# A change to a kernel

A Trainium2 kernel in raw Bass. Each change is traced through the code before it is run; then its result is given, and at the end why.

## The inputs

From the reference program:

~~~python
D_MODEL = 1024
BATCH = 1
SEQ = 512
DEPTH = 2
N_MEM = 256
HEAD_DIM = 64
ROPE_DIM = HEAD_DIM // 4
ROPE_THETA = 500000.0
RMS_EPS = 1e-6
N_TOK_HEADS = 12
N_MEM_HEADS = 4
MIX_WIDTH = (N_TOK_HEADS + N_MEM_HEADS) * HEAD_DIM
MEM_Q = N_MEM_HEADS * HEAD_DIM
D_FF = ((8 * D_MODEL // 3 + 255) // 256) * 256
Q_BLOCK = 128
DSA_KV_RANK = 128
DSA_NOPE = HEAD_DIM - ROPE_DIM
IDX_HEADS = 8
IDX_DIM = 64
DSA_TOPK_MAX = 256
DSA_COLS = [N_TOK_HEADS * HEAD_DIM, DSA_KV_RANK, ROPE_DIM,
            IDX_HEADS * IDX_DIM, IDX_DIM, IDX_HEADS, MEM_Q]
NSA_GROUPS = 2
NSA_HPG = N_TOK_HEADS // NSA_GROUPS
CMP_LEN = 32
CMP_STRIDE = 16
CMP_HIDDEN = 128
SLC_LEN = 64
SLC_TOP_MAX = 16
WIN = 512
NSA_Q_BLOCK = 64
FORCE_SCORE = 1e9
NSA_KV = NSA_GROUPS * HEAD_DIM
NSA_COLS = [N_TOK_HEADS * HEAD_DIM, NSA_KV, NSA_KV, NSA_KV, NSA_KV, NSA_KV, NSA_KV,
            N_TOK_HEADS * 3, MEM_Q]
N_A = (DEPTH + 1) // 2
N_B = DEPTH // 2
N_MIXERS = 2
N_GLA_LAYERS = (DEPTH + 1) // 2
def setup_inputs(seed=0):
    out = dict(first_inputs(seed))
    for name, value in second_inputs(seed + 1).items():
        if name != "x":
            out[name + "_2"] = value
    return out
def setup_inputs(seed=0):
    import zlib
    import numpy as np
    out = dict(_drawn_inputs(seed))
    spreads = {}
    factors = {'mem_norm': 8.0,
     'dsa_ckv_norm': 4.453,
     'nsa_cmp_pos_k': 64.0,
     'gla_b_gate_up_2': 8.0,
     'swa_sinks_2': 8.0,
     'ffn_norm': 3.913,
     'nsa_cmp_pos_v': 5.606,
     'nsa_cmp_k_w1': 4.038,
     'nsa_cmp_k_w2': 3.84}
    for name, (base, spread) in spreads.items():
        noise = np.random.default_rng([zlib.crc32(name.encode()), seed]).standard_normal(out[name].shape)
        drawn = base * np.exp(spread * noise) if base else spread * noise
        out[name] = __import__('jax').numpy.asarray(drawn.astype(out[name].dtype))
    for name, factor in factors.items():
        out[name] = (out[name] * factor).astype(out[name].dtype)
    return out
~~~

## The kernel

This version passes the check below. Parts that the changes do not touch are left out, as marked.

~~~python
from contextlib import ExitStack
import numpy as np
import concourse.bass as bass
from concourse import mybir
F32 = mybir.dt.float32
F32R = mybir.dt.float32r
BF16 = mybir.dt.bfloat16
I32 = mybir.dt.int32
ALU = mybir.AluOpType
ACT = mybir.ActivationFunctionType
AX = mybir.AxisListType
P = 128
SEQ, D, N_MEM, DEPTH = 512, 1024, 256, 2
KT = D // P
TT = SEQ // P
HD, ROPE = 64, 16
# ... lines 17 to 21 left out
N_CMP = (SEQ - 32) // 16 + 1
# ... lines 23 to 79 left out
JOB, CHUNK, SMALL = {}, {}, {}
_chunks = _small = 0
for _n, (_name, _c) in enumerate(JOBS):
    JOB[_name], CHUNK[_name], SMALL[_name] = _n, _chunks, _small
# ... lines 84 to 103 left out
UNITS = [("dsa", 48), ("mem0", 16), ("nsa0", 54), ("nsa1", 54), ("mem1", 16), ("swa0", 32), ("swa1", 32)]
UNIT0 = {n: sum(c for _, c in UNITS[:k]) for k, (n, _) in enumerate(UNITS)}
STAGED = {"dsa": 0, "mem0": 12, "nsa0": 16, "nsa1": 22, "mem1": 28, "swa0": 32, "swa1": 40}
PER_PAIR = {n: 18 if n.startswith("nsa") else 8 for n, _ in UNITS}
STREAMS = [[("dsa", 6, 0), ("mem0", 1, 0), ("mem0", 1, 1)],
           [("nsa0", 3, 0), ("nsa1", 3, 0), ("mem1", 1, 0), ("mem1", 1, 1)],
           [("swa0", 4, 0), ("swa1", 4, 0)]]
def attention_unit(kind, u):
    if kind.startswith("nsa"):
        hh, r = divmod(u, 9)
        return (hh, (r - 1) // 2, 1 + (r - 1) % 2) if r else (hh, 0, 0)
    return u // 4, u % 4, 1
def compressed(kind, u):
    return kind.startswith("nsa") and u % 9 == 0
def slot_of(kind, u):
    return u % (9 if kind.startswith("nsa") else 8)
# ... lines 120 to 125 stand in the diff
        per = PER_PAIR[kind]
        follow = passes[n + 1] if n + 1 < len(passes) else None
        if n == 0:
            begin(lambda u: (kind, pair, u, 0))
        if pairs > 1:
            with eng.Fori(0, pairs - 1) as i:
                pair_of_heads(per, lambda u: (kind, pair, u, i) if u < per else (kind, pair, u - per, i + 1))
        def at(u):
            if u < per:
                return kind, pair, u, pairs - 1
            return (follow[0], follow[2], u - per, 0) if follow else None
# ... lines 137 to 145 left out
def program(nc, A):
    with ExitStack() as ctx:
        def sb(name, shape, dt=F32, where=ctx):
            return where.enter_context(nc.sbuf_tensor(name, shape, dt))
        def sem(name):
            return ctx.enter_context(nc.semaphore(name))
# ... lines 152 to 186 left out
            act_hi = sb("act_hi", [P, FT, SEQ], F32R, s)
            act_lo = sb("act_lo", [P, FT, SEQ], F32R, s)
        with ExitStack() as s:
            q1 = sb("q1", [P, 6, SEQ], where=s)
            qmem1 = sb("qmem1", [P, 2, SEQ], where=s)
# ... lines 192 to 198 stand in the diff
            c_scale = sb("c_scale", [P, TT, 1], where=s)
            cmp_hk = sb("cmp_hk", [P, 2 * N_CMP], where=s)
            with ExitStack() as s2:
                cmp_hv = sb("cmp_hv", [P, 2, TT, 32], where=s2)
            nsa_mask = sb("nsa_mask", [P, SEQ], BF16, s)
# ... lines 204 to 212 left out
            with ExitStack() as s2:
                cmp_w1 = [sb(f"cmp_w1{c}", [P, CMP_PAIRS, P], where=s2) for c in "kv"]
                cmp_x = [sb(f"cmp_x{c}", [P, CMP_PAIRS, 2, N_CMP], where=s2) for c in "kv"]
            q_nsa = sb("q_nsa", [P, TOK_HEADS, SEQ], F32R, s)
            rstd_nsa = sb("rstd_nsa", [P, SEQ], where=s)
# ... lines 218 to 277 left out
        masks_b = sb("masks_b", [P, 2 * P + TT * 32], BF16)
        ident_b = sb("ident_b", [P, P], BF16)
# ... lines 280 to 300 left out
        q_plain, q_pos0 = diag, spare
        bank = [ctx.enter_context(nc.psum_tensor(f"bank{b}", [P, SEQ], F32)) for b in range(8)]
        score_bank, probT_bank, o_bank = bank[2:4] + bank[0:2], bank[4:6], bank[6:8]
# ... lines 304 to 324 left out
        evacuated = [sem(f"evacuated{b}") for b in range(2)]
# ... lines 326 to 337 left out
        ckv_normed, roped = sem("ckv_normed"), sem("roped")
# ... lines 339 to 341 left out
        q_staged, pos0_staged = sem("q_staged"), sem("pos0_staged")
        q_rounded, q_split, k_rounded, k_split = sem("q_rounded"), sem("q_split"), sem("k_rounded"), sem("k_split")
        scores_ready, max_ready, probs_ready = sem("scores_ready"), sem("max_ready"), sem("probs_ready")
# ... lines 345 to 366 left out
        def wait_evacuated(eng, name, later=0):
            n = JOB[name]
            eng.wait_ge(evacuated[n % 2], n // 2 + 1 + later)
# ... lines 370 to 375 left out
        def of(name):
            return bank[JOB[name] % 2]
# ... lines 378 to 407 left out
        def both_groups(raw, hi):
            for g in range(2):
                rows, others = slice(HD * g, HD * g + HD), slice(HD - HD * g, P - HD * g)
                for to in (rows, others):
                    yield raw[rows, :], hi[rows, g, :], hi[to, g, :], (to, g)
        def both_heads(kind, j, tile):
            q = split_queries(kind)[0]
            for hh in range(2):
                rows, others = slice(HD * hh, HD * hh + HD), slice(HD - HD * hh, P - HD * hh)
# ... lines 417 to 419 left out
        def _(sp):
            def load(t, per=0, i=0):
                if per or t >= RAW:
                    sp.wait_ge(lo_ready, t - RAW + 1 + per * i)
                src = A["weights"][t] if not per else \
                    A["weights"][bass.ds(i * per + t, 1)].rearrange("a p n -> p (a n)")
                sp.dma_start(w_raw[:, t % RAW, :], src).then_inc(raw_loaded[t % RAW], 16)
# ... lines 427 to 430 left out
            for dst, src in ((ident[:, :], A["ident"]), (masks[:, :], A["masks"]), (perm[:, :], A["perm"]), (rope_c[:, :], A["rope_c"]),
                             (rope_s[:, :], A["rope_s"])):
                sp.dma_start(dst, src).then_inc(consts_in, 16)
            load(2)
            sp.dma_start(memx[:, :, :], A["memT"]).then_inc(mem_in, 16)
            for dst, src in ((w_uk[:, :], A["w_uk"]), (w_uv[:, :], A["w_uv"]), (sinks[:, :], A["sinks"])):
                sp.dma_start(dst, src).then_inc(consts_in, 16)
# ... lines 438 to 445 left out
        def _(pool):
# ... lines 447 to 461 left out
            def stage(hh, kind, pair, u, i):
                rows = slice(HD * hh, HD * hh + HD)
                before = STAGED[kind] + 2 * pair + hh + 2 * i
                if not isinstance(before, int) or before:
                    pool.wait_ge(q_staged, before)
                if kind.startswith("mem"):
                    wait_evacuated(pool, f"q{kind}.{pair}")
# ... lines 469 to 478 stand in the diff
            def attention_begin(at):
                for hh in range(2):
                    stage(hh, *at(0))
            def add_sink(kind, pair, u, i):
                head, four = heads_before(kind, u), slice(slot_of(kind, u), slot_of(kind, u) + TT)
                pool.wait_ge(sink_ready, head + 1 + 2 * i)
                nc.gpsimd.tensor_tensor(oscale[:, four], psum_p[:, four], sinkexp[:, four], ALU.add).then_inc(sum_ready, 1)
            def pair_of_heads(per, at):
                for hh in range(2):
                    half = range(hh * per // 2, (hh + 1) * per // 2)
                    if at(0)[0].startswith("swa"):
                        add_sink(*at(half[0]))
                    if at(per):
                        kind, pair, u, i = at(half[-1])
                        pool.wait_ge(scores_ready, UNIT0[kind] + pair * per + u + 1 + per * i)
                        stage(hh, *at(per))
# ... lines 495 to 550 left out
        def _(pe):
            def bank_free(n, per=0, i=0):
                if per or n >= 2:
                    pe.wait_ge(evacuated[n % 2], n // 2 + per // 2 * i)
# ... lines 555 to 564 left out
            def filler(n, out):
                for _ in range(n):
                    nc.tensor.matmul(out[:, 0:3 * P], ident_b[:, :], masks_b[:, :], start=True, stop=True)
# ... lines 568 to 621 left out
            def sum_of(job, sources, n=SEQ, inverse=True, fill=0):
# ... lines 623 to 628 left out
                if inverse:
                    filler(fill, bank[4])
                    inverse_roots(job, n)
            def spread(out, by_token, tiles=TT):
                for a in range(tiles):
                    r = nc.tensor.matmul(out[:, a * P:(a + 1) * P], by_token[:, a:a + 1].to_broadcast([P, P]), ident[:, :], start=True, stop=True)
# ... lines 635 to 640 left out
            def sum_squares(name, n=SEQ):
                post = name in SUMMED
                if post:
                    filler(11, bank[4])
# ... lines 645 to 669 left out
            def scores(kind, pair, u, i):
                hh, qt, br = attention_unit(kind, u)
                per, o, l = PER_PAIR[kind], HD * hh, int(kind[3]) if kind[3:] else 0
                g = UNIT0[kind] + pair * per + u
                out = score_bank[bank_of(kind, u)]
                if u % (per // 2) == 0:
# ... lines 676 to 685 stand in the diff
                n = len(kts) * P
                if kind.startswith("mem"):
                    nc.tensor.matmul(out[:, 0:n], q_plain[o:o + HD, qt * P:(qt + 1) * P], k_mem[o:o + HD, l, pair, :],
                                     start=True, stop=True).then_inc(scores_ready, 1)
                    return
                q = staged(kind)[:, hh, qt * P:(qt + 1) * P]
                if kind == "dsa":
                    ks = [k[:, 0:n] for k in k_dsa]
                elif kind.startswith("swa"):
                    ks = [k[:, l, kts[0] * P:(qt + 1) * P] for k in k_swa]
                else:
                    ks = [k[:, 2 * (br - 1) + l, 0:n] for k in k_nsa]
                for part, k in enumerate(ks):
                    r = nc.tensor.matmul(out[:, 0:n], q, k, start=part == 0, stop=part == 1)
                r.then_inc(scores_ready, 1)
            def transposes(kind, pair, u, i):
                _, qt, br = attention_unit(kind, u)
                per = PER_PAIR[kind]
                g = UNIT0[kind] + pair * per + u
                pe.wait_ge(probs_ready, g + 3 + per * i)
                pe.wait_ge(probT_ready[g % 2], g // 2 + 1 + per // 2 * i)
                for n in range(1 if compressed(kind, u) else len(key_tiles(kind, qt, br))):
                    r = nc.tensor.transpose(probT_bank[g % 2][:, n * P:(n + 1) * P], prob[:, g % 2, n * P:(n + 1) * P], ident[:, :])
                r.then_inc(transposed, 1)
            def values(kind, pair, u, i):
                hh, qt, br = attention_unit(kind, u)
# ... lines 712 to 718 left out
                if compressed(kind, u):
# ... lines 720 to 723 left out
                for n, kt in enumerate(kts):
                    if kind == "dsa":
                        v = dsa_v[:, kt, :]
                    elif kind.startswith("mem"):
                        v = v_mem[:, l, kt, (2 * pair + hh) * HD:(2 * pair + hh + 1) * HD]
                    elif kind.startswith("swa"):
                        v = sv[:, kt, l * HD:(l + 1) * HD]
                    else:
                        v = v_nsa[:, kt, (br - 1) * P + l * HD:(br - 1) * P + (l + 1) * HD]
# ... lines 733 to 738 stand in the diff
                    scores(*at(u))
                filler({"dsa": 0, "nsa0": 3, "swa0": 13}[at(0)[0]], o_bank[1])
                for u in range(2):
                    transposes(*at(u))
# ... lines 743 to 749 left out
            def concat(prefix, kind, units):
                o_tok = output_of(kind)
                pe.wait_ge(o_done, 2 + units)
                for j in range(KT):
                    name = f"{prefix}.{j}"
                    if j >= 2:
                        filler(2, bank[2])
# ... lines 757 to 760 left out
            def up(prefix, tiles, norm):
                n0, t0 = JOB[f"{prefix}.0"], CHUNK[f"{prefix}.0"]
                def products(u, i=0):
                    bank_free(n0 + u, 4, i)
                    chunk_ready(t0 + u, 4, i)
                    out = bank[(n0 + u) % 2][:, :]
# ... lines 767 to 776 left out
            def up_late(prefix, tiles, norm):
                n0, t0 = JOB[f"{prefix}.0"], CHUNK[f"{prefix}.0"]
                def tile(u, i=0):
                    bank_free(n0 + u, 4, i)
                    chunk_ready(t0 + u, 4, i)
                    return bank[(n0 + u) % 2][:, :]
# ... lines 783 to 812 left out
            pe.sem_inc(transposed, 2)
            pe.sem_inc(pv_done, 2)
# ... lines 815 to 841 left out
            pe.wait_ge(roped, 1)
            to_tokens("widx", kx)
            turn("qidx3")
            def first_index_scores():
                pe.wait_ge(roped, 5)
                pe.wait_ge(kidx_copied, 1)
                index_scores(1)
            def scores_after_filler():
                filler(14, index_bank(4))
# ... lines 851 to 874 left out
            column_tile("q0.0")
            column_tile("q0.1")
            pe.wait_ge(idx_relu, 3 * IDX_HEADS)
            for j in range(2, 6):
                turn(f"q0.{j - 2}")
# ... lines 880 to 889 stand in the diff
                for name in ("q0.5", "qmem0.1"):
                    wait_evacuated(pe, name)
            attention_stream(pe, STREAMS[0], lambda at: attention_begin(at, banks_free), pair_of_heads)
            for l in range(DEPTH):
                if l == 1:
                    def hidden(c, name):
                        bank_free(JOB[name])
                        pe.wait_ge(cmp_built, 4 * (c + 1))
                        for p_ in range(CMP_PAIRS):
                            r = nc.tensor.matmul(of(name)[:, 0:2 * N_CMP], cmp_w1[c][:, p_, :],
# ... lines 900 to 908 left out
                    column_tile("q1.0")
                    rope("ks")
                    column_tile("q1.1")
                    hidden(0, "cmp_hk")
                    rope("kw")
                    column_tile("q1.2")
                    hidden(1, "cmp_hv")
                    column_tile("q1.3")
                    bank_free(JOB["cmp_k"])
                    wait_evacuated(pe, "cmp_hk")
                    nc.tensor.matmul(of("cmp_k")[:, 0:2 * N_CMP], cmp_w2k[:, :], cmp_hk[:, :], start=True, stop=True).then_inc(small_done, 1)
# ... lines 920 to 925 left out
                    rope("q1.0")
                    column_tile("q1.4")
                    rope("q1.1")
                    column_tile("q1.5")
                    rope("q1.2")
                    token_tiles("vsw.a", 0, (0, 1))
                    rope("q1.3")
                    token_tiles("vsw.b", 2, (2, 3))
                    rope("q1.4")
# ... lines 935 to 939 left out
                    pe.wait_ge(roped, len(ROPES))
# ... lines 941 to 943 left out
                    def banks_free():
                        for name in ("gatesT", "qmem1.1"):
                            wait_evacuated(pe, name)
# ... lines 947 to 1044 left out
            for l in range(DEPTH):
                if l == 1:
# ... lines 1047 to 1056 left out
                    def banks_free():
                        for j in (KT - 2, KT - 1):
                            wait_evacuated(pe, f"sq{j}")
# ... lines 1060 to 1071 left out
        def _(act):
            following = [0]
            def split(t, per=0, i=0):
# ... lines 1075 to 1077 left out
                nc.scalar.activation(w_hi[:, t % RING, :], w_raw[:, t % RAW, :], ACT.Copy).then_inc(hi_ready, 1)
# ... lines 1079 to 1082 left out
            def product(name, c=None):
                n = dict(JOBS)[name]
                if n:
                    split_ahead(CHUNK[name] + n - 1)
                wait_product(act, name)
            def move(name, out, src=None, func=ACT.Copy, **how):
                product(name)
                nc.scalar.activation(out, of(name)[:, 0:SEQ] if src is None else src, func, **how).then_inc(evacuated[JOB[name] % 2], 1)
            def square(k, name, src, n=SEQ, ready=None, later=0):
# ... lines 1092 to 1094 left out
                nc.scalar.activation(square_of(name, k, n), src, ACT.Square).then_inc(sq_done, 1)
            def deviation(job, n=SEQ, scale=1.0):
# ... lines 1097 to 1101 left out
                nc.scalar.activation(root[:, 0:n // P], of(job)[:, 0:n // P], ACT.Sqrt, scale=scale, bias=eps[:, 0:1]).then_inc(evacuated[JOB[job] % 2], 1)
# ... lines 1103 to 1110 left out
            def move_now(name, out, src=None, **how):
                wait_product(act, name)
                nc.scalar.activation(out, of(name)[:, 0:SEQ] if src is None else src, ACT.Copy, **how).then_inc(evacuated[JOB[name] % 2], 1)
# ... lines 1114 to 1141 left out
            def round_queries(kind, j, tile):
                for part, hi, _ in both_heads(kind, j, tile):
                    nc.scalar.activation(hi, part, ACT.Copy).then_inc(q_rounded, 1)
            def round_keys(raw, hi):
                for part, _, to, _ in both_groups(raw, hi):
                    nc.scalar.activation(to, part, ACT.Copy).then_inc(k_rounded, 1)
# ... lines 1148 to 1163 left out
            def move_transposed(kind, pair, u, i):
# ... lines 1165 to 1169 left out
                nc.scalar.activation(probT[:, g % 2, 0:n], probT_bank[g % 2][:, 0:n], ACT.Copy).then_inc(probT_ready[g % 2], 1)
# ... lines 1171 to 1182 left out
            def concat(prefix, n):
                hi, _ = concat_of(n)
                for j in range(KT):
                    name = f"{prefix}.{j}"
                    product(name)
                    nc.scalar.activation(hi[:, j, :], of(name)[:, :], ACT.Copy).then_inc(cat_rounded, 1)
# ... lines 1189 to 1197 left out
            def up_gated(l):
                t0 = CHUNK[f"up{l}.0"]
                def body(i, ahead):
                    for f in range(2):
# ... lines 1202 to 1207 left out
                        nc.scalar.activation(act_hi[:, bass.ds(2 * i + f, 1), :].rearrange("p a n -> p (a n)"), tmp[:, f, :], ACT.Copy).then_inc(act_rounded, 1)
                loop(t0, FT // 2, 4, body)
            def up_relu(l, half):
                t0, n0 = CHUNK[f"mup{l}{half}.0"], JOB[f"mup{l}{half}.0"]
                c0 = 2 * FT + HALF_FT * (2 * l + half)
                def body(i, ahead):
                    for f in range(4):
# ... lines 1215 to 1217 left out
                        nc.scalar.activation(sq[:, f % 2, :], bank[(n0 + f) % 2][:, :], ACT.Relu).then_inc(relu_done, 1)
                        act.wait_ge(act_made, c0 + f + 1 + 4 * i)
                        nc.scalar.activation(mact_hi[:, bass.ds(4 * i + f, 1), :].rearrange("p a n -> p (a n)"), tmp[:, f % 2, :], ACT.Copy).then_inc(act_rounded, 1)
                loop(t0, HALF_FT // 4, 4, body)
            def down(prefix, per_tile, step, name, src):
                t0, n0 = CHUNK[f"{prefix}.0"], JOB[f"{prefix}.0"]
                def body(i, ahead):
                    for j in range(step):
                        for c in range(per_tile):
                            ahead(j * per_tile + c)
                        act.wait_ge(evacuated[(n0 + j) % 2], (n0 + j) // 2 + 1 + step // 2 * i)
# ... lines 1229 to 1235 left out
                        if name == "final":
                            act.wait_ge(gained_sq_added, j + 1 + step * i)
                            nc.scalar.activation(tmp[:, j % 2, :], tile, ACT.Square,
                                                 scale=cols[:, bass.ds(GAINS.index("final") * KT + j + step * i, 1)]).then_inc(gained_sq_done, 1)
                loop(t0, KT // step, step * per_tile, body)
            act.sem_inc(probs_ready, 2)
            act.sem_inc(probT_ready[0], 1)
# ... lines 1243 to 1254 left out
            def memory_values(l):
# ... lines 1256 to 1260 left out
                r.then_inc(evacuated[JOB[name] % 2], 1)
            def ckv_root():
# ... lines 1263 to 1265 left out
                r.then_inc(evacuated[JOB["ckvsum"] % 2], 1)
# ... lines 1267 to 1290 left out
            act.wait_ge(roped, 1)
            nc.scalar.activation(kidx2[HD:P, :], kx[0:HD, :], ACT.Copy).then_inc(kidx_copied, 1)
# ... lines 1293 to 1300 left out
            nc.scalar.activation(ckv[:, :], of("ckv")[:, :], ACT.Copy).then_inc(act_step, 1)
            nc.scalar.activation(ckv_n[:, :], of("ckv")[:, :], ACT.Square).then_inc(evacuated[JOB["ckv"] % 2], 1)
# ... lines 1303 to 1317 left out
            for o in (0, HD):
                nc.scalar.activation(dsa_k[o:o + ROPE, :], kx[HD:HD + ROPE, :], ACT.Copy).then_inc(act_step, 1)
            act.wait_ge(act_step, 3)
            nc.scalar.activation(k_dsa[0][:, :], dsa_k[:, :], ACT.Copy).then_inc(k_rounded, 1)
# ... lines 1322 to 1324 left out
            def round_rotated0(j):
                act.wait_ge(roped, 6 + j)
                round_queries("dsa", j, q0[:, j, :])
            for j in range(6):
                move(f"q0.{j}", q0[:, j, :], scale=SCALE)
# ... lines 1330 to 1334 left out
            move("qmem0.1", qmem0[:, 1, :], scale=SCALE)
            round_rotated0(5)
            attention_stream(act, STREAMS[0], attention_begin, pair_of_heads)
            for l in range(DEPTH):
                if l == 1:
# ... lines 1340 to 1345 left out
                    move("ks", k_raw[:, 0, :])
# ... lines 1347 to 1349 left out
                    def round_rotated(j):
                        act.wait_ge(roped, 14 + j)
                        round_queries("nsa0", j, q1r[:, j % 2, :])
                    move("kw", k_raw[:, 1, :])
                    move("q1.0", q1[:, 0, :], scale=SCALE)
                    move("q1.1", q1[:, 1, :], scale=SCALE)
                    act.wait_ge(roped, 12)
                    round_keys(k_raw[:, 0, :], k_nsa[0][:, 0:2, :])
                    move("cmp_hk", cmp_hk[:, :], of("cmp_hk")[:, 0:2 * N_CMP], ACT.Gelu_apprx_tanh)
                    move("q1.2", q1[:, 2, :], scale=SCALE)
                    act.wait_ge(roped, 13)
                    round_keys(k_raw[:, 1, :], k_nsa[0][:, 2:4, :])
# ... lines 1362 to 1368 stand in the diff
                        r = nc.scalar.activation(v_cmp[rows, :, a * HD:(a + 1) * HD],
                                                 of("cmp_v")[rows, 0:2 * HD].rearrange("p (g n) -> p g n", g=2), ACT.Copy)
                    r.then_inc(evacuated[JOB["cmp_v"] % 2], 1)
                    for j in range(4, 6):
                        move(f"q1.{j}", q1[:, j, :], scale=SCALE)
                        round_rotated(j - 4)
                    act.wait_ge(inverse_ready, INVERSES.index("inv.attn1") + 1)
                    def values(name, first):
                        product(name)
# ... lines 1378 to 1380 left out
                        r.then_inc(evacuated[JOB[name] % 2], 1)
# ... lines 1382 to 1385 left out
                    move("gates", diag[:, :])
                    round_rotated(4)
                    move("qmem1.0", qmem1[:, 0, :], scale=SCALE)
                    round_rotated(5)
                    product("gatesT")
                    for a in range(TT):
                        r = nc.scalar.activation(gates[:, a, :], of("gatesT")[:, a * P:a * P + 3 * TOK_HEADS], ACT.Sigmoid, scale=inv_root[:, a:a + 1])
                    r.then_inc(evacuated[JOB["gatesT"] % 2], 1)
                    move("qmem1.1", qmem1[:, 1, :], scale=SCALE)
# ... lines 1395 to 1406 left out
            move("glr", glr[:, :])
# ... lines 1408 to 1425 left out
            def gla_values(h, part):
# ... lines 1427 to 1431 left out
                r.then_inc(evacuated[JOB[name] % 2], 1)
# ... lines 1433 to 1443 left out
            for stage, h in GLA_STAGES:
# ... lines 1445 to 1451 left out
                elif stage == "outputs":
                    for j in range(2):
# ... lines 1454 to 1457 left out
                        nc.scalar.activation(g_o[j][:, h, :], of(name)[:, :], ACT.Copy).then_inc(act_step, 1)
                        nc.scalar.activation(sq[:, j, :], of(name)[:, :], ACT.Square).then_inc(evacuated[JOB[name] % 2], 1)
                elif stage == "sum":
                    deviation(f"gosum{h}", scale=float(KT // 2))
                elif stage == "split":
                    wait_product(act, "go3.1")
                    for j in range(2):
                        act.wait_ge(go_made, 2 * h + j + 1)
                        nc.scalar.activation(gla_hi[:, 2 * h + j, :], gsilu[:, 2 * h + j, :], ACT.Copy).then_inc(go_rounded, 1)
# ... lines 1467 to 1506 left out
        def _(dve):
# ... lines 1508 to 1520 left out
            def roots_on_diagonal(job, n=SEQ):
                a = n // P
                if job[4:] in ROOTED:
                    wait_product(dve, job)
                    nc.vector.tensor_tensor(inv_root[:, :], of(job)[:, 0:TT], eps_out[:, :], ALU.add).then_inc(evacuated[JOB[job] % 2], 1)
# ... lines 1526 to 1541 left out
            def release(job):
                dve.sem_inc(evacuated[JOB[inverse_of(job)] % 2], 1)
            def rope(name, tables=(rope_c, rope_s)):
                raw, out, t = rope_tile(name)
                wait_evacuated(dve, name)
                if ROPES.index(name):
                    dve.wait_ge(roped, ROPES.index(name))
                nc.vector.tensor_tensor(t[:, 0, :], raw, tables[0][:, :], ALU.mult).then_inc(dve_step, 1)
                steps[0] += 1
                if name in TURNED:
                    dve.wait_ge(turned, TURNED.index(name) + 1)
                    step(nc.vector.tensor_tensor(turned_bank(name)[:, :], turned_bank(name)[:, :], tables[1][:, :], ALU.mult))
                    nc.vector.tensor_tensor(out, t[:, 0, :], turned_bank(name)[:, :], ALU.add).then_inc(roped, 1)
                    return
                else:
                    job = f"rope.{name}"
                    wait_product(dve, job)
                    nc.vector.tensor_tensor(t[:, 1, :], of(job)[:, :], tables[1][:, :], ALU.mult).then_inc(evacuated[JOB[job] % 2], 1)
                    dve.wait_ge(dve_step, steps[0])
                    wait_evacuated(dve, job)
                nc.vector.tensor_tensor(out, t[:, 0, :], t[:, 1, :], ALU.add).then_inc(roped, 1)
# ... lines 1563 to 1584 left out
                    nc.vector.tensor_tensor(lo[to, g, :], part, rounded.bitcast(F32), ALU.subtract).then_inc(k_split, 1)
            def masked_minimum(src, mask, least, s4):
                dve.sem_inc(masking, 1)
                nc.vector.tensor_tensor_reduce(src, src, mask, -1.0, least, ALU.add, ALU.min, nmax[:, s4:s4 + 1]).then_inc(max_ready, 1)
            def maximum(kind, pair, u, i):
                _, qt, br = attention_unit(kind, u)
                per, group = PER_PAIR[kind], int(kind[3]) if kind[3:] else 0
# ... lines 1592 to 1598 stand in the diff
                    nc.vector.tensor_scalar(c_max[:, :, 0], c_max[:, :, 0], NEG / 10, None, ALU.max).then_inc(rawmax_ready, 1)
                    dve.wait_ge(rawmax_ready, r0 + 2 + 4 * i)
                    nc.vector.tensor_tensor(c_shift[:, :, :], src, c_max[:, :, :].to_broadcast([P, TT, 32]), ALU.subtract).then_inc(max_ready, 1)
                    return
                n = P * len(key_tiles(kind, qt, br))
                src = score_bank[bank_of(kind, u)][:, 0:n]
                if kind.startswith("swa"):
                    head = 8 * group + u // 4 + 2 * i
                    least = sink_now[:, u // TT % 2:u // TT % 2 + 1]
                    if u % TT == 0:
                        nc.vector.tensor_copy(least, nsinks[:, bass.ds(head, 1)]).then_inc(sink_held, 1)
                        dve.wait_ge(sink_held, heads_before(kind, u) + 1 + 2 * i)
                    masked_minimum(src, masks_b[:, 2 * P - n:2 * P], least, s4)
                    if u % TT == TT - 1:
                        four = slice(s4 - TT + 1, s4 + 1)
                        dve.wait_ge(max_ready, g + 1 + per * i)
                        nc.vector.tensor_scalar(sink_shift[:, four], nmax[:, four], sinks[:, bass.ds(head, 1)], None, ALU.add).then_inc(sink_shifted, 1)
                elif kind.startswith("mem"):
                    nc.vector.tensor_reduce(nmax[:, s4:s4 + 1], src, AX.X, ALU.max, negate=True).then_inc(max_ready, 1)
                else:
                    masked_minimum(src, dsa_mask[:, qt, 0:n] if kind == "dsa" else nsa_mask[:, SEQ - n:SEQ], 3e38, s4)
            def move_transposed(kind, pair, u, i):
                _, qt, br = attention_unit(kind, u)
                per = PER_PAIR[kind]
                g, n = UNIT0[kind] + pair * per + u, P if compressed(kind, u) else P * len(key_tiles(kind, qt, br))
# ... lines 1624 to 1626 left out
            def output(kind, pair, u, i):
                hh, qt, br = attention_unit(kind, u)
                per, o_tok, group = PER_PAIR[kind], output_of(kind), int(kind[3]) if kind[3:] else 0
                g, s4 = UNIT0[kind] + pair * per + u, slot_of(kind, u)
                nsa, swa = kind.startswith("nsa"), kind.startswith("swa")
                out = o_bank[g // TT % 2] if swa else o_bank[g % 2]
                if kind.startswith("mem"):
                    c = (TOK_HEADS + 2 * pair + hh) * HD
                    of_head = slice(c, c + HD)
                else:
                    of_head = bass.ds(((6 if nsa else 8) * group + hh) * HD + P * i, HD)
                gate, gate2 = (bass.ds((6 * group + hh) * 3 + br + 6 * i, n) for n in (1, 2))
                r1 = g if g < UNIT0["nsa0"] else g - (UNIT0["mem1"] - UNIT0["nsa0"])
                if compressed(kind, u):
# ... lines 1641 to 1649 left out
                    nc.vector.tensor_tensor(o_tok[:, :, of_head], out[:, 0:TT * HD].rearrange("p (a n) -> p a n", a=TT),
                                            c_scale[:, :, :].to_broadcast([P, TT, HD]), ALU.mult).then_inc(o_done, 1)
                    return
                if swa:
# ... lines 1654 to 1658 left out
                    if u % TT == TT - 1:
                        dve.wait_ge(rinv_ready, UNIT0["swa0"] - (UNIT0["mem1"] - UNIT0["nsa0"]) + head + 1 + 2 * i)
# ... lines 1661 to 1697 left out
            def concat(prefix, n):
                hi, lo = concat_of(n)
                for j in range(KT):
                    name = f"{prefix}.{j}"
                    dve.wait_ge(cat_rounded, KT * n + j + 1)
                    nc.vector.tensor_tensor(lo[:, j, :], of(name)[:, :], hi[:, j, :].bitcast(F32), ALU.subtract).then_inc(evacuated[JOB[name] % 2], 1)
# ... lines 1704 to 1712 left out
            def up_gated(l):
                n0, t0 = JOB[f"up{l}.0"], CHUNK[f"up{l}.0"]
                with dve.Fori(0, FT // 2) as i:
                    for f in range(2):
# ... lines 1717 to 1719 left out
                        nc.vector.tensor_tensor(sq[:, f, :], bank[b % 2][:, :], rstd_late[:, :], ALU.mult).then_inc(gate_normed, 1)
                        dve.wait_ge(gate_normed, c + 1 + 2 * i)
                        dve.sem_inc(evacuated[b % 2], 1)
                        dve.wait_ge(chunks_used, t0 + 2 * f + 2 + 4 * i)
                        nc.vector.tensor_tensor(tmp[:, f, :], bank[(b + 1) % 2][:, :], rstd_late[:, :], ALU.mult).then_inc(up_normed, 1)
                        dve.wait_ge(up_normed, c + 1 + 2 * i)
                        dve.sem_inc(evacuated[(b + 1) % 2], 1)
# ... lines 1727 to 1732 left out
            def up_relu(l, half):
                n0, t0 = JOB[f"mup{l}{half}.0"], CHUNK[f"mup{l}{half}.0"]
                c0, r0 = 2 * FT + HALF_FT * (2 * l + half), HALF_FT * (2 * l + half)
                with dve.Fori(0, HALF_FT // 4) as i:
                    for f in range(4):
                        b = n0 + f
                        dve.wait_ge(relu_done, r0 + f + 1 + 4 * i)
                        nc.vector.tensor_tensor(tmp[:, f % 2, :], sq[:, f % 2, :], bank[b % 2][:, :], ALU.mult).then_inc(act_made, 1)
                        dve.wait_ge(act_made, c0 + f + 1 + 4 * i)
                        dve.sem_inc(evacuated[b % 2], 1)
# ... lines 1743 to 1746 left out
            def down(prefix, per_tile, step_, name, dst, add):
# ... lines 1748 to 1751 left out
                with dve.Fori(0, KT // step_) as i:
                    for j in range(step_):
# ... lines 1754 to 1757 left out
                        ins.then_inc(evacuated[(n0 + j) % 2], 1)
# ... lines 1759 to 1770 left out
            dve.sem_inc(o_done, 2)
            dve.sem_inc(probT_ready[1], 1)
# ... lines 1773 to 1781 left out
            nc.vector.tensor_copy(masks_b[:, :], masks[:, :]).then_inc(consts_made, 1)
# ... lines 1783 to 1805 left out
            def index_sums():
                tile = score[0][:, :]
                for h in range(IDX_HEADS):
                    dve.wait_ge(idx_relu, h + 1)
                    step(nc.vector.scalar_tensor_tensor(tile, index_bank(h)[:, 0:2 * P], widx[:, 1, h:h + 1], tile, ALU.mult, ALU.add))
                    dve.sem_inc(idx_summed, 1)
# ... lines 1812 to 1828 left out
            nc.vector.scalar_tensor_tensor(ckv_n[:, :], ckv[:, :], col("ckv"), of("ckvinv")[:, :], ALU.mult, ALU.mult).then_inc(
                evacuated[JOB["ckvinv"] % 2], 1)
            wait_evacuated(dve, "ckvinv")
            dve.sem_inc(ckv_normed, 1)
# ... lines 1833 to 1845 left out
            dve.wait_ge(roped, 11)
            dve.wait_ge(dsa_masked, TT)
            attention_stream(dve, STREAMS[0], begin_then_rests, pair_of_heads)
            for l in range(DEPTH):
                if l == 1:
                    inverse_late("attn1", rstd_nsa)
                    def compressed_input(name, c):
                        wait_product(dve, name)
                        nc.vector.tensor_tensor(tmp[:, c, :], of(name)[:, :], rstd_nsa[:, :], ALU.mult).then_inc(evacuated[JOB[name] % 2], 1)
                    def windows(name, c):
                        wait_evacuated(dve, name)
                        for g in range(2):
                            rows = slice(HD * g, HD * g + HD)
                            for half in range(2):
                                tok = tmp[rows, c, half:half + 16 * (N_CMP - 1) + 2 * (CMP_PAIRS - 1) + 1]
                                out = cmp_x[c][HD * half:HD * half + HD, :, g, :]
                                pos = cmp_pos[c][rows, half, :].unsqueeze(2).to_broadcast([HD, CMP_PAIRS, N_CMP])
                                win = bass.AP(tok.tensor, tok.offset, [tok.ap[0], [2, CMP_PAIRS], [16, N_CMP]])
                                nc.vector.tensor_tensor(out, win, pos, ALU.add).then_inc(cmp_built, 1)
                    compressed_input("kc", 0)
# ... lines 1866 to 1871 stand in the diff
                    dve.wait_ge(cmp_in, 96)
                    windows("kc", 0)
                    compressed_input("vc", 1)
                    windows("vc", 1)
                    for w, name in enumerate(("ks", "kw")):
                        rope(name)
                        rest_of_both(1 + 4 * w, k_raw[:, w, :], k_nsa[0][:, 2 * w:2 * w + 2, :], k_nsa[1][:, 2 * w:2 * w + 2, :])
                    for j in range(6):
                        rope(f"q1.{j}")
                        if j:
                            rest_of_queries("nsa0", j - 1, q1r[:, (j - 1) % 2, :])
                    rest_of_queries("nsa0", 5, q1r[:, 5 % 2, :])
                    wait_product(dve, "cmp_v")
                    step(nc.vector.memset(nsa_mask[:, 0:SEQ - P], 0.0))
                    step(nc.vector.tensor_copy(nsa_mask[:, SEQ - P:SEQ], masks_b[:, P:2 * P]))
                    wait_evacuated(dve, "gatesT")
                    dve.wait_ge(roped, len(ROPES))
                    attention_stream(dve, STREAMS[1], attention_begin, pair_of_heads)
                if l == 0:
                    of_final, of_next = (slice(GAINS.index(n) * KT, (GAINS.index(n) + 1) * KT) for n in ("final", "mixpre0"))
# ... lines 1892 to 1895 left out
                for j in range(KT):
                    name = f"wo{l}.{j}"
                    wait_product(dve, name)
                    nc.vector.tensor_tensor(x[:, j, :], x[:, j, :], of(name)[:, :], ALU.add).then_inc(evacuated[JOB[name] % 2], 1)
# ... lines 1900 to 1907 left out
            dve.sem_inc(inverse_ready, 1)
# ... lines 1909 to 1941 left out
            def gla_scores(h):
                name = f"gatt{h}"
                wait_product(dve, name)
                nc.vector.copy_predicated(attT[:, h % 2, :, :], gla_mask[:, :].unsqueeze(1).to_broadcast([P, TT, P]),
                                          of(name)[:, :].rearrange("p (a n) -> p a n", a=TT)).then_inc(evacuated[JOB[name] % 2], 1)
# ... lines 1947 to 1966 left out
            def gate_normed_by_root(h):
                name = f"gg{h}"
                wait_product(dve, name)
                nc.vector.tensor_tensor(gsilu[:, h, :], of(name)[:, :], rstd_late[:, :], ALU.mult).then_inc(evacuated[JOB[name] % 2], 1)
# ... lines 1971 to 1988 left out
            for l in range(DEPTH):
                if l == 1:
# ... lines 1991 to 1994 left out
                    def projected(name, n, out, bias, *scale):
                        wait_product(dve, name)
                        nc.vector.tensor_tensor(out, of(name)[:, :], rstd_late[:, :], ALU.mult).then_inc(evacuated[JOB[name] % 2], 1)
# ... lines 1998 to 2013 left out
                for j in range(KT):
# ... lines 2015 to 2020 left out
                    ins.then_inc(evacuated[JOB[name] % 2], 1)
# ... lines 2022 to 2134 left out
        for name, src in (("attn", "attn_norm"), ("ffn", "ffn_norm"), ("mem", "mem_norm"), ("mixpre", "ln_mix_pre_2"),
                          ("mixpost", "ln_mix_post_2"), ("mlppre", "ln_mlp_pre_2"), ("mlppost", "ln_mlp_post_2")):
# ... lines 2137 to 2158 left out
def build(nc, arrays):
    A = {n[3:]: nc.dram_tensor(n, a.shape, mybir.dt.from_np(a.dtype), kind="ExternalInput").ap() for n, a in arrays.items()}
    A["out"] = nc.dram_tensor("out", (KT, P, SEQ), F32, kind="ExternalOutput").ap()
# ... lines 2162 to 2170 left out
~~~

## The check

Each version is built for the chip and then run in the instruction-level simulator with its race detector on. The run must end, and the outputs must be finite and agree with the reference within bounds. A version can fail by a data race, a semaphore race, a deadlock, NaN or inf, wrong values, a read of memory that it has not written, or a refusal by the build. The simulator fills memory that was never written with NaN and refuses most reads of bytes that still belong to an earlier tile.

## Change 1, to the kernel above

~~~diff
--- before.py
+++ after.py
@@ -120,6 +120,8 @@
 def moved_by_vector(kind, u):
     return not kind.startswith(("nsa", "swa")) and u % 4 == 1
 def bank_of(kind, u):
+    if compressed(kind, u):
+        return 3
     return u % (3 if kind.startswith("nsa") else 4)
 def attention_stream(eng, passes, begin, pair_of_heads):
     for n, (kind, pairs, pair) in enumerate(passes):
@@ -192,7 +194,7 @@
             k_nsa = [sb(f"k_nsa_{part}", [P, 4, SEQ], F32R, s) for part in ("hi", "lo")]
             v_nsa = sb("v_nsa", [P, TT, 2 * P], where=s)
             gates = sb("gates", [P, TT, 3 * TOK_HEADS], where=s)
-            k_cmp = sb("k_cmp", [P, 2 * N_CMP], where=s)
+            k_cmp = sb("k_cmp", [P, 2, 64], where=s)
             v_cmp = sb("v_cmp", [P, 2, TT * HD + TT], where=s)
             c_max = sb("c_max", [P, TT, 1], where=s)
             c_shift = sb("c_shift", [P, TT, 32], where=s)
@@ -469,10 +471,10 @@
                     source, rstd = (qmem0, rstd_dsa) if kind == "mem0" else (qmem1, rstd_nsa)
                     nc.gpsimd.tensor_tensor(q_plain[rows, :], source[rows, pair, :], rstd[rows, :], ALU.mult).then_inc(q_staged, 1)
                     return
-                if kind.startswith("nsa"):
-                    src = q1[rows, bass.ds(i + 3 * int(kind[3]), 1), :].rearrange("p a n -> p (a n)")
-                    nc.gpsimd.tensor_tensor(q_pos0[rows, :], src, rstd_nsa[rows, :], ALU.mult).then_inc(pos0_staged, 1)
-                    pool.wait_ge(pos0_staged, 6 * int(kind[3]) + hh + 1 + 2 * i)
+                if kind.startswith("nsa") and hh == 0:
+                    src = q1[:, bass.ds(i + 3 * int(kind[3]), 1), :].rearrange("p a n -> p (a n)")
+                    nc.gpsimd.tensor_tensor(q_pos0[:, :], src, rstd_nsa[:, :], ALU.mult).then_inc(pos0_staged, 1)
+                    pool.wait_ge(pos0_staged, 3 * int(kind[3]) + 1 + i)
                 q, head, _ = split_queries(kind)
                 src = q[:, bass.ds(head + hh + 2 * i, 1), :].rearrange("p a n -> p (a n)")
                 nc.gpsimd.tensor_copy(staged(kind)[:, hh, :], src).then_inc(q_staged, 1)
@@ -676,10 +678,13 @@
                     pe.wait_ge(q_staged, STAGED[kind] + 2 * pair + hh + 1 + 2 * i)
                 pe.wait_ge(probs_ready, g - kind.startswith("swa") + per * i)
                 if compressed(kind, u):
-                    nc.tensor.matmul(out[:, 0:P], ident_b[:, :], masks_b[:, 2 * P:3 * P], start=True, stop=False)
+                    if hh:
+                        pe.sem_inc(scores_ready, 1)
+                        return
+                    of_blocks = masks_b[:, 2 * P:3 * P].rearrange("p (a c) -> p a c", a=TT).unsqueeze(2).to_broadcast([P, TT, 2, 32])
+                    nc.tensor.matmul(out[:, 0:2 * P], ident_b[:, :], of_blocks, start=True, stop=False)
                     for a in range(TT):
-                        r = nc.tensor.matmul(out[:, 32 * a:32 * a + N_CMP], q_pos0[o:o + HD, a * P:(a + 1) * P],
-                                             k_cmp[o:o + HD, l * N_CMP:(l + 1) * N_CMP], start=False, stop=a == TT - 1)
+                        r = nc.tensor.matmul(out[:, 64 * a:64 * a + 64], q_pos0[:, a * P:(a + 1) * P], k_cmp[:, l, :], start=False, stop=a == TT - 1)
                     r.then_inc(scores_ready, 1)
                     return
                 kts = key_tiles(kind, qt, br)
@@ -733,6 +738,8 @@
                     r = nc.tensor.matmul(output_place(kind, u, g), probT[:, g % 2, n * P:(n + 1) * P], v, start=n == 0, stop=n == len(kts) - 1)
                 r.then_inc(pv_done, 1)
             def attention_begin(at, banks_free=None):
+                if at(0)[0] == "nsa0":
+                    banks_free()
                 for u in range(4):
                     if u == 2 and banks_free:
                         banks_free()
@@ -880,10 +887,11 @@
                 column_tile(f"q0.{j}")
             turn("q0.4")
             around("qmem0.1", {2: lambda: turn("q0.5")})
+            pe.wait_ge(roped, 6)
+            filler(24, bank[2])
             pe.wait_ge(roped, 11)
             for name in ("dsa_v", "mv1"):
                 wait_evacuated(pe, name)
-            filler(20, bank[7])
             pe.wait_ge(mem_scaled, DEPTH)
             pe.wait_ge(k_split, 1)
             def banks_free():
@@ -1362,7 +1370,12 @@
                     hidden = of("cmp_hv")[:, 0:2 * N_CMP].rearrange("p (g c) -> p g c", g=2)
                     move("cmp_hv", cmp_hv[:, :, :, 0:N_CMP], hidden.unsqueeze(2).to_broadcast([P, 2, TT, N_CMP]), ACT.Gelu_apprx_tanh)
                     move("q1.3", q1[:, 3, :], scale=SCALE)
-                    move("cmp_k", k_cmp[:, :], of("cmp_k")[:, 0:2 * N_CMP])
+                    product("cmp_k")
+                    for hh in range(2):
+                        rows = slice(HD * hh, HD * hh + HD)
+                        r = nc.scalar.activation(k_cmp[rows, :, 32 * hh:32 * hh + N_CMP],
+                                                 of("cmp_k")[rows, 0:2 * N_CMP].rearrange("p (g c) -> p g c", g=2), ACT.Copy)
+                    r.then_inc(evacuated[JOB["cmp_k"] % 2], 1)
                     product("cmp_v")
                     for a in range(TT):
                         rows = slice(32 * a, 32 * a + 32)
@@ -1592,7 +1605,7 @@
                 g, s4 = UNIT0[kind] + pair * per + u, slot_of(kind, u)
                 dve.wait_ge(scores_ready, g + 1 + per * i)
                 if compressed(kind, u):
-                    src = score_bank[bank_of(kind, u)][:, 0:P].rearrange("p (a c) -> p a c", a=TT)
+                    src = score_bank[bank_of(kind, u)][:, 0:2 * P].rearrange("p (a h c) -> p a h c", a=TT, h=2)[:, :, u // 9, :]
                     r0 = 2 * (6 * group + u // 9)
                     nc.vector.tensor_reduce(c_max[:, :, 0], src, AX.X, ALU.max).then_inc(rawmax_ready, 1)
                     dve.wait_ge(rawmax_ready, r0 + 1 + 4 * i)
@@ -1866,6 +1879,7 @@
                     for table in (rope_c, rope_s):
                         step(nc.vector.tensor_tensor(table[:, :], table[:, :], rstd_nsa[:, :], ALU.mult))
                     nc.vector.memset(cmp_hv[:, :, :, N_CMP:32], 0.0)
+                    nc.vector.memset(k_cmp[:, :, :], 0.0)
                     step(nc.vector.memset(v_cmp[:, :, :], 0.0))
                     for a in range(TT):
                         nc.vector.memset(v_cmp[32 * a:32 * a + 32, :, TT * HD + a:TT * HD + a + 1], 1.0)
~~~

### Trace

1. Hunks in order.
 - `bank_of` returns 3 for compressed units; `score_bank[3]` is `bank[1]`.
 - `k_cmp` goes from `[P, 62]` to `[P, 2, 64]` fp32, 264 bytes more per partition.
 - Pool `stage`: `q_pos0` is written once per pair for all 128 rows, and the `pos0_staged` count becomes 3 per group.
 - PE `scores`: unit u = 0 computes both heads into 256 columns; unit u = 9 issues only `pe.sem_inc(scores_ready, 1)`.
 - PE `attention_begin`: `banks_free()` is called early for nsa0.
 - Layer 0: a filler into `bank[2]` after `roped` 6 replaces one into `bank[7]`.
 - ACT: `cmp_k` is moved as two half-partition copies.
 - DVE: `src` becomes a 4-D view indexed by `u // 9`.
 - DVE: a memset of `k_cmp`.

2. Does `score_bank[3]` collide with other units? Within nsa the other units use `u % 3`, so slots 0 to 2. Slot 3 is written at u = 0 and last read by DVE at u = 9. The next write is u = 0 of the next pair, local index 18. Its wait is `probs_ready >= g`. With the starting `act.sem_inc(probs_ready, 2)`, that means unit g-3 (local 15) is finished, so unit 9 is long past. In mem1, u = 3 takes slot 3 after nsa1's unit 9. mem1's u = 0, 1, 2 take slots 0, 1, 2, last used by nsa units 15, 16, 17, each exactly g-3. The bank reuse is ordered.

3. Is `bank[1]` free at the first compressed unit? It serves odd jobs through `of(name)`. The added `banks_free()` waits for `gatesT` and `qmem1.1` before u = 0. ACT evacuates both before it enters attention, so the earlier wait makes no cycle. The second call at u = 2 is already satisfied.

4. Pool. For nsa0, i = 0, 1, 2, the counts waited for are 1, 2, 3; for nsa1 they are 4, 5, 6. One increment happens per pair, so they match. Can the whole-row write overwrite head 1's queries too early? `stage(0, next)` waits for `scores_ready` at local unit 8. Head 1's compressed product is now made at u = 0, so its read of `q_pos0` precedes unit 8's product. The PE reaches u = 0 only after `q_staged`, and that increment follows the Pool's own `pos0_staged` wait. This holds.

5. Arithmetic. `k_cmp[rows, :, 32*hh:32*hh+31]` places rows 0-63 in columns 0-30 and rows 64-127 in columns 32-62; the rest is zero by memset. A K = 128 product therefore gives head 0 in columns 64a..64a+31 and head 1 in 64a+32..64a+63. The earlier code read `k_cmp[o:o+HD, ...]` for each head, so each half already held the needed keys. The mask matmul covers TT*2*32 = 256 columns with `start=True`, and the four products accumulate on it. The DVE view `(a h c)` with h = `u // 9` (0 or 1) picks the same columns. Column 31 of each block keeps the mask plus zero. The values agree.

6. Operands. Moving size is 256 for the mask and 64 for each product, with 1 KiB of output in one bank. The ACT copy reads PSUM and writes SBUF with equal shapes `[64, 2, 31]`. DVE reads one PSUM tensor. All are legal by the printed rules.

7. The `k_cmp` memset: is it ordered before the ACT copies? It precedes `step(nc.vector.memset(v_cmp...))` and then `windows`, whose `cmp_built` increments gate `hidden` on the PE, then `cmp_hk`, then `cmp_k`, which ACT waits for. DVE is a FIFO queue. The growth is small and the SBUF total cannot be formed here.

8. The filler in `bank[2]`: `roped >= 6` means the rope of `q0.0` is done. `turned_bank` is left out, so which bank `q0.0` held is not visible. No conflict is shown, and the later scores into `bank[2]` come from the same engine.

9. The bare increment: `if hh: pe.sem_inc(scores_ready, 1); return`. Unit 8's increment rides on its last matmul, `r.then_inc(scores_ready, 1)`. Can unit 9's increment land before unit 8's matmul is finished?
 - Take nsa0, pair 0, with B = UNIT0["nsa0"] = 64. DVE waits for B+9 before reading unit 8's scores. Units 0 to 7 give B+8; the ninth increment should be unit 8's matmul.
 - Before the `sem_inc`, the PE waits for `q_staged` (Pool work for head 1) and for `probs_ready >= B+9`, which means unit 6 is finished. Neither waits on unit 8.
 - The begin block issues four scores ahead and two transposes. Between scores 8 and 9 the loop body would then issue transposes of about unit 6 and values of about unit 4. `transposes` waits for `probs_ready` g+3, unit 6 again, and for `probT_ready` of unit 4. These also stop short of unit 8. Lines 743 to 749 are left out, so the exact order is not seen, but this lookahead gives no such wait.

10. The Trainium skill's PSUM page states that sequencer-only instructions wait for earlier engine instructions to be dispatched, not completed, and that an increment on a trailing nop can fire while a matmul is in flight. A bare `sem_inc` is of that sort. So the count B+9 can be met by unit 9's increment with unit 8's matmul pending, and DVE's wait for unit 8 can pass on it. DVE would then read the bank being written.

11. Is the same form ordered elsewhere in the kernel? `up_gated` has `dve.wait_ge(gate_normed, ...)` before `dve.sem_inc(evacuated[b % 2], 1)`, and `ckvinv` has `wait_evacuated(dve, "ckvinv")` before `dve.sem_inc(ckv_normed, 1)`. There, completion is awaited first. `pe.sem_inc(transposed, 2)` is a starting credit that stands ahead of the attention work. The new increment sits mid-stream among matmul increments of the same semaphore with no wait on unit 8, and it recurs in all six nsa pairs.

12. Unit 9's own read is sound: its data came from unit 0's matmuls, which DVE had already awaited. The weak point is unit 8's wait, and Pool's wait for unit 8 in `pair_of_heads` shares it. Values, banks, staging and shapes hold. The forecast is a semaphore race on `scores_ready`, the data read from the bank following from it. The remaining doubt is whether the simulator lets a PE increment overtake a pending matmul, and whether a left-out wait orders the two.

Verdict before the run: it fails with a semaphore race (chance of passing: 40 in 100).

### Result

The version failed with a semaphore race.

~~~text
SemaphoreRace: PE (I-3475) increments semaphore 164:scores_ready from 73 to 74 and is not ordered after DVE (I-14202)'s wait for it >= 72, which can be met by PE (I-3441) (incremented it to 72) and also by this update: on hardware the wait may pass after either.
~~~

## Trying a fix

Step 9 found it: unit 9's bare `pe.sem_inc(scores_ready, 1)` makes 73 to 74 (I-3475). DVE's wait for 72 is unit 7's, met by I-3441. The PE must await count 73, `g + per * i`, first; this also covers unit 8's DVE and Pool waits.

~~~diff
--- before.py
+++ after.py
@@ -680,4 +680,5 @@
                 if compressed(kind, u):
                     if hh:
+                        pe.wait_ge(scores_ready, g + per * i)
                         pe.sem_inc(scores_ready, 1)
                         return
~~~

At unit 9 of the first pair, `g + per * i` is 64 + 9 = 73, exactly the increments of units 0 to 72. The bare increment then follows every increment that the waits for 72 and 73 count, and later matmuls follow it. Unit 8's matmul is already issued, so the PE wait cannot deadlock. The remaining risk is a hidden second fault, such as the filler in `bank[2]` or the shared bank. Chance of passing: 86 in 100.

The patched version passed the check.

The run confirms that awaiting count 73 before the bare increment closes the race, and no second fault shows; the patched version was not run on a chip. The patch cures the fault, because unit 9's increment now follows those of units 7 and 8. It gives up an overlap: at unit 9 the PE holds its later instructions until unit 8's last product is complete. The rest of the change stays.

## Why change 1 failed

An increment that a wait for at least a count did not count is safe when it is ordered after that wait, or after the increments that the wait counted. The message applies this rule, and the PSUM page of the Trainium skill gives the ground: a sequencer-only instruction waits for dispatch, not completion. Matmuls complete in program order, so before the change unit 9's own matmuls, carrying `r.then_inc(scores_ready, 1)`, protected these waits. By that page a chip could be harmed too, with DVE reading scores still being written (not run).

The trace in hindsight. The trace's forecast was right. Steps 9 and 10 decided it: a bare increment amid matmul increments, guarded only up to unit 6.

Step 12 is too narrow in "The weak point is unit 8's wait": unit 7's wait is open as well, and it is the one the message names. Step 9 found that unit 6 was the last finished unit but followed only B+9.

Step 9's order of transposes and values between scores 8 and 9 rested on left-out lines. The result settles that no such line orders the increment, and that the checker lets a PE `sem_inc` meet a wait meant for an earlier matmul. The patched version keeps the bank, mask, `k_cmp`, filler and staging edits, so those closures stand in the simulator.

To carry over. When a unit loses its matmuls but its count is kept by a bare `sem_inc` on the same semaphore, list every consumer wait beyond the last unit known finished, since the increment can meet any of them. Each such wait is safe if the increment is ordered after the wait itself, or after the increments that the wait counted, as when the engine first awaits the count that its earlier matmuls must reach.
